# A change to a kernel

A Trainium2 kernel in raw Bass. Each change is traced through the code before it is run; then its result is given, and at the end why.

## The inputs

From the reference program:

~~~python
D_MODEL = 1024
BATCH = 1
SEQ = 256
DEPTH = 2
CHUNK = 64
Q_BLOCK = 128
N_MIXERS = 3
EPS = 1e-6
RET_HEADS = 4
RET_DK = D_MODEL
RET_DV = 2 * D_MODEL
RET_HK = RET_DK // RET_HEADS
RET_HV = RET_DV // RET_HEADS
RET_IN = 2 * RET_DK + 2 * RET_DV
ROPE_BASE = 10000.0
FOX_HEADS = 16
FOX_HD = 64
FOX_W = FOX_HEADS * FOX_HD
FOX_IN = 4 * FOX_W + FOX_HEADS
FOX_FORGET_BIAS = 2.0
GLA_HEADS = 4
GLA_DK = D_MODEL // 2
GLA_DV = D_MODEL
GLA_HK = GLA_DK // GLA_HEADS
GLA_HV = GLA_DV // GLA_HEADS
GLA_RANK = 16
GLA_TAU = 16.0
GLA_IN = 2 * GLA_DK + 2 * GLA_DV + GLA_RANK
MAX_POS_OFFSET = 100000
DEEPNORM_ALPHA = (2.0 * DEPTH) ** 0.25
DEEPNORM_BETA = (8.0 * DEPTH) ** -0.25
LN_EPS = 1e-5
NEG_INF = -1e30
CONV_KERNEL = 31
SHORT_KERNEL = 3
NSA_HEADS = 16
NSA_KV_HEADS = 4
NSA_GROUP = NSA_HEADS // NSA_KV_HEADS
HEAD_DIM = D_MODEL // NSA_HEADS
CMP_BLOCK = 32
CMP_STRIDE = 16
SLC_BLOCK = 64
SLC_TOP_N = 16
SLC_FORCED_LOCAL = 2
FORCE_BONUS = 1e4
WINDOW = 512
NSA_QBLK = 64
def setup_inputs(seed=0):
    out = dict(first_inputs(seed))
    for name, value in second_inputs(seed + 1).items():
        if name != "x":
            out[name + "_2"] = value
    return out
def setup_inputs(seed=0):
    import zlib
    import numpy as np
    out = dict(_drawn_inputs(seed))
    spreads = {}
    factors = {'norm_g': 3.479,
     'fox_b_f': 3.172,
     'fox_q_gain': 8.0,
     'fox_k_gain': 8.0,
     'final_g': 48.484,
     'conf_b_dw_2': 36.952,
     'conf_ln_g_2': 93.876,
     'conf_ln_b_2': 109.505}
    for name, (base, spread) in spreads.items():
        noise = np.random.default_rng([zlib.crc32(name.encode()), seed]).standard_normal(out[name].shape)
        drawn = base * np.exp(spread * noise) if base else spread * noise
        out[name] = __import__('jax').numpy.asarray(drawn.astype(out[name].dtype))
    for name, factor in factors.items():
        out[name] = (out[name] * factor).astype(out[name].dtype)
    return out
~~~

## The kernel

This version passes the check below. Parts that the changes do not touch are left out, as marked.

~~~python
from contextlib import ExitStack
import numpy as np
import concourse.bass as bass
from concourse import mybir
F32 = mybir.dt.float32
I32 = mybir.dt.int32
ACT = mybir.ActivationFunctionType
ALU = mybir.AluOpType
AX = mybir.AxisListType
P = 128
D = 1024
KB = D // P
T = 256
NT = T // P
CHUNK = 64
RH, RHK, RHV = 4, 256, 512
RV = RH * RHV
FH, FD = 16, 64
# ... lines 19 to 29 left out
RMS_EPS = 1e-6
LN_EPS = 1e-5
ALPHA = float((2.0 * 2) ** 0.25)
BIG = 1e30
RING = 3
UNITS = 4
MOD_BUFS = 5
COLS = 512
ROWS = 4
# ... lines 39 to 46 left out
V_C, V_NORM, V_CB, V_CG, V_CBETA, V_SC = 0, 1, 3, 4, 5, 6
V_DW = V_SC + STAPS
NVEC = V_DW + TAPS
REGION = 15360
C_IDENT, C_TRI, C_ONES = 0, 128, 256
# ... lines 52 to 65 left out
    half = RHK // 2
# ... lines 67 to 89 left out
PLAN = weight_plan()
CHUNK_AT = {key: n for n, key in enumerate(PLAN)}
PRE = len(PLAN)
# ... lines 93 to 99 stand in the diff
    g += [("mod_cols", 1, "D")] + [("ret_s", h, "D") for h in range(2)]
    g += [("ret_g", i, "A") for i in range(4, 6)] + [("ret_s", h, "D") for h in range(2, RH)]
    g += [("ret_o", i, "D") for i in range(4)]
    g += [("ret_g", i, "A") for i in range(6, 8)]
    g += [("ret_o", i, "D") for i in range(4, 8)]
    g += [("ret_uT", i, "S") for i in range(8)]
# ... lines 106 to 113 stand in the diff
    for i in range(FH + 3):
        if i < FH:
            g += [("fox_s", i, "D")]
        if 2 <= i < FH + 2:
            g += [("fox_pT", i - 2, "A")]
# ... lines 119 to 142 left out
BANKS = bank_plan()
BANK_AT = {(name, i): n for n, (name, i, _) in enumerate(BANKS)}
NBANK = 8
EMPTIER = {"A": "A", "D": "D", "S": "D"}
def emptied_by(n):
    who = EMPTIER[BANKS[n][2]]
    return who, sum(EMPTIER[b[2]] == who for b in BANKS[:n + 1])
# ... lines 150 to 160 left out
PRE_UNITS_COUNTED = sum(unit_counted(u) for u in range(2 * PRE))
def unit_bank(u):
    name, i = PLAN[u // 2]
# ... lines 164 to 171 stand in the diff
def build(nc, t, out):
    ctx = ExitStack()
    with ctx:
        def sb(name, shape, dt=F32):
            return ctx.enter_context(nc.sbuf_tensor(name, shape, dt))
        def sem(name):
            return ctx.enter_context(nc.semaphore(name))
        ring = sb("ring", [P, RING, ROWS * D])
        F32R = mybir.dt.float32r
        units_at = nc.sbuf_base
        units = sb("units", [P, UNITS, 2, ROWS * D // 2], F32R)
        mod_first = nc.alloc_sbuf_tensor_at("mod_first", [P, MOD_BUFS, 3 * D], F32, offset=units_at)
# ... lines 184 to 190 stand in the diff
        fence = sb("fence", [P, REGION])
        const = sb("const", [P, C_END])
        vec = sb("vec", [P, KB, NVEC])
        c_act = sb("c_act", [P, KB])
        in_scale = sb("in_scale", [P, KB])
        in_shift = sb("in_shift", [P, KB])
# ... lines 197 to 203 stand in the diff
        cum = sb("cum", [P, NT, FH])
        mx = sb("mx", [P, 2, 2])
        rsum = sb("rsum", [P, 2, 2])
        rinv = sb("rinv", [P, 2, 2])
        sumsq = sb("sumsq", [P, NT])
# ... lines 209 to 220 left out
        def region(at, *shape):
            n = int(np.prod(shape))
            v = R[:, at:at + n]
            if len(shape) == 2:
                return v.rearrange("p (a b) -> p a b", a=shape[0])
            if len(shape) == 3:
                return v.rearrange("p (a b c) -> p a b c", a=shape[0], b=shape[1])
            return v
        ident = const[:, C_IDENT:C_IDENT + P]
# ... lines 230 to 235 left out
        xn = region(0, NT, D)
# ... lines 237 to 245 left out
        acc = region(12288, 3 * D)
        decay = region(12288, RH, T)
        dec_p = region(13312, 2, 3 * P)
        half_rows = region(3072, 2, 512)
# ... lines 250 to 260 stand in the diff
        prob = region(13056, 2, 384)
        probT = region(13824, 4, 384)
        u_pad = region(0, KB, TAPS - 1 + T)
# ... lines 264 to 270 left out
        final_row = region(14336, D)
# ... lines 272 to 283 left out
        e_acc = region(7168, NT, D)
# ... lines 285 to 289 left out
        out_g = gate[:, :]
        out_b = region(13312, D)
# ... lines 292 to 297 left out
        acc_seeded = sem("acc_seeded")
# ... lines 299 to 301 left out
        small_loaded = sem("small_loaded")
        bf_loaded = sem("bf_loaded")
# ... lines 304 to 310 left out
        affine_low = sem("affine_low")
# ... lines 312 to 317 left out
        emptied = {"A": sem("bank_emptied_by_scalar"), "D": sem("bank_emptied_by_vector")}
        c_ready = sem("c_ready")
        acc_clear = sem("acc_clear")
        sumsq_ready = sem("sumsq_ready")
        root_asked = sem("root_asked")
        root_ready = sem("root_ready")
        xn_ready = sem("xn_ready")
# ... lines 325 to 330 left out
        logf_in = sem("logf_in")
# ... lines 332 to 353 left out
        gate_emptied = sem("gate_emptied")
        up_emptied = sem("up_emptied")
# ... lines 356 to 359 left out
        vector_step = sem("vector_step")
# ... lines 361 to 396 left out
        def unit_parts(n, half):
            size = ROWS * D // 2
            src = ring[:, n % RING, half * size:(half + 1) * size]
            dst = [units[:, (2 * n + half) % UNITS, i, :] for i in range(2)]
# ... lines 401 to 428 left out
        def sweeps(eng, body, before=None):
# ... lines 430 to 443 left out
        def _(sp):
# ... lines 445 to 460 left out
            for n in range(PRE):
                if n >= RING:
                    sp.wait_ge(unit_ready, 2 * (n - RING) + 2)
                dst, src = pre_load(n)
# ... lines 465 to 468 left out
            def expert(e, q, more, number):
                for j in range(PER_EXPERT):
                    sp.wait_ge(unit_ready, e * (2 * PER_EXPERT) + 2 * (PRE + j - RING) + 2)
                    if j < 2 * PAIRS:
                        w = t["moe_w_gate_2"] if j % 2 == 0 else t["moe_w_up_2"]
                        src = w[0].rearrange("e (k p) n -> e p k n", p=P)[
                            bass.ds(e - number * NE, 1), :, :, (j // 2) * COLS:(j // 2 + 1) * COLS]
                        dst = as_cols(ring[:, (PRE + j) % RING], KB)
                    else:
                        r = (j - 2 * PAIRS) * ROWS
                        src = t["moe_w_down_2"][0].rearrange("e (r p) n -> e p r n", p=P)[
                            bass.ds(e - number * NE, 1), :, r:r + ROWS, :]
                        dst = as_rows(ring[:, (PRE + j) % RING], ROWS)
                    sp.dma_start(dst, src.rearrange("o p k n -> (o p) k n")).then_inc(slot_filled[(PRE + j) % RING], 16)
# ... lines 483 to 488 left out
        def _(pe):
            mm = nc.tensor.matmul
            def take_bank(name, i):
                n = BANK_AT[name, i]
                if n >= NBANK:
                    who, count = emptied_by(n - NBANK)
                    pe.wait_ge(emptied[who], count)
                return psum[:, n % NBANK, :]
            def wait_emptied(name, i):
                who, count = emptied_by(BANK_AT[name, i])
                pe.wait_ge(emptied[who], count)
# ... lines 500 to 506 left out
            def transpose_in(name, src, ready=None):
                banks = [take_bank(name, g) for g in range(4)]
                for tt in range(NT):
                    if ready is not None:
                        ready(tt)
                    for g in range(4):
                        for j in range(2):
                            last = nc.tensor.transpose(banks[g][:, j * T + tt * P:j * T + (tt + 1) * P],
# ... lines 515 to 521 stand in the diff
                    w = unit(n, half, lambda a: as_cols(a, 4))
# ... lines 523 to 528 stand in the diff
                            last.then_inc(bank_filled, 1)
                    if half == 0:
                        last.then_inc(weights_used, 1)
            def feature_chunk(name, i, ready=None):
# ... lines 533 to 580 left out
            def modulation_columns(i):
# ... lines 582 to 586 left out
                for m in range(2 * KB):
                    last = mm(b[:, m:m + 1], acc[:, m * P:(m + 1) * P], ones[:, 0:1], start=True, stop=True)
                last.then_inc(bank_filled, 1)
            def modulation_gate(i):
                for half in range(2):
# ... lines 592 to 599 stand in the diff
                    feature_chunk(name, c, (lambda g: pe.wait_ge(affine_low, g + 1)) if (name, c) == ("ret_q", 0) else None)
            for c in range(4):
                token_chunk("ret_v", c)
# ... lines 603 to 609 left out
            def ret_read(h):
# ... lines 611 to 613 left out
                mm(b, p[:, 0:P], rv[:, 0, cols_h], start=True, stop=True).then_inc(bank_filled, 1)
                b = take_bank("ret_o", 2 * h + 1)
                mm(b, p[:, P:2 * P], rv[:, 0, cols_h], start=True, stop=False)
                mm(b, p[:, 2 * P:3 * P], rv[:, 1, cols_h], start=False, stop=True).then_inc(bank_filled, 1)
# ... lines 618 to 620 left out
            wait_emptied("ret_k", RH - 1)
# ... lines 622 to 632 left out
            for h in range(RH):
                pe.wait_ge(ret_u_ready, 2 * (h + 1))
                for g in range(2 * h, 2 * h + 2):
                    b = take_bank("ret_uT", g)
                    for j in range(2):
                        for tt in range(NT):
                            last = nc.tensor.transpose(b[:, j * T + tt * P:j * T + (tt + 1) * P],
                                                       rg[:, tt, (2 * g + j) * P:(2 * g + j + 1) * P], ident)
                    last.then_inc(bank_filled, 1)
# ... lines 642 to 648 stand in the diff
                for k in range(KB):
                    f = b[:, 2 * tt * FH:2 * (tt + 1) * FH]
# ... lines 651 to 659 stand in the diff
                feature_chunk("fox_g", c)
            pe.wait_ge(logf_ready, 1)
            b = take_bank("fox_cum", 0)
            mm(b[:, 0:FH], tri, logf[:, 0, :], start=True, stop=True)
            mm(b[:, FH:2 * FH], ones, logf[:, 0, :], start=True, stop=False)
            mm(b[:, FH:2 * FH], tri, logf[:, 1, :], start=False, stop=True)
            mm(b[0:FH, P:2 * P], logf[:, 0, :], tri, start=True, stop=True)
            mm(b[0:FH, 2 * P:3 * P], logf[:, 0, :], ones, start=True, stop=False)
            mm(b[0:FH, 2 * P:3 * P], logf[:, 1, :], tri, start=False, stop=True).then_inc(bank_filled, 1)
            wait_emptied("fox_q", 3)
            transpose_in("fox_qT", fq_tok)
            wait_emptied("fox_k", 3)
# ... lines 672 to 681 stand in the diff
            def fox_turn(h):
                b = take_bank("fox_pT", h)
                pe.wait_ge(probs_ready, h + 1)
                for j in range(3):
                    last = nc.tensor.transpose(b[:, j * P:(j + 1) * P], prob[:, h % 2, j * P:(j + 1) * P], ident)
# ... lines 687 to 696 left out
            for i in range(FH + 3):
                if i < FH:
                    if i % 4 == 0:
                        wait_emptied("fox_qT", i // 4)
# ... lines 701 to 768 left out
            def wide_product(e, q, j):
# ... lines 770 to 773 left out
                for half in range(2):
                    w = expert_unit(e, q, j, half, lambda a: as_cols(a, 4))
                    for k in range(4):
                        kk = 4 * half + k
# ... lines 778 to 833 left out
        def _(act):
            act.dma_start(x[:, :, :], t["x"][0].rearrange("(t p) d -> p t d", p=P)).then_inc(x_loaded, 16)
            act.dma_start(pos_i, t["positions"][0:1, :].to_broadcast([P, T])).then_inc(pos_loaded, 16)
            act.dma_start(wf[:, :, :], cols(w_fox, 4 * D, FH)).then_inc(small_loaded, 16)
            act.dma_start(w_router[:, :, :], cols(t["moe_w_router_2"][0], 0, NE)).then_inc(small_loaded, 16)
            for j in range(2):
                act.dma_start(gains[j * FD:(j + 1) * FD, 0:1], t["fox_q_gain"].rearrange("a d -> d a")
                              ).then_inc(small_loaded, 16)
                act.dma_start(gains[j * FD:(j + 1) * FD, 1:2], t["fox_k_gain"].rearrange("a d -> d a")
                              ).then_inc(small_loaded, 16)
            def bank(name, i):
                n = BANK_AT[name, i]
                act.wait_ge(bank_filled, n + 1)
                return psum[:, n % NBANK, :]
            def pairs(b):
                return b.rearrange("p (j n) -> p j n", j=2)
            def wait_emptied(name, i):
                who, count = emptied_by(BANK_AT[name, i])
                act.wait_ge(emptied[who], count)
            split = [0]
            def highs_until(n):
                for m in range(split[0], n + 1):
                    act.wait_ge(slot_filled[m % RING], 16 * (m // RING + 1))
                    parts = used_units(m)
                    for half, narrow in parts:
                        if 2 * m + half >= UNITS:
                            act.wait_ge(*released(2 * m + half - UNITS))
                        src, dst = unit_parts(m, half)
                        if narrow:
                            src, dst = narrow(src), [narrow(d) for d in dst]
                        nc.scalar.copy(dst[0], src).then_inc(unit_high, 3 - len(parts))
                split[0] = max(split[0], n + 1)
            def square_rows(junk, ready=None):
# ... lines 867 to 875 stand in the diff
                    n = 4 * i + g
                    if n >= 2:
                        act.wait_ge(affine_low, n - 1)
                    for j in range(2):
                        k = 2 * g + j
                        last = nc.scalar.activation(affine_t[:, 2 * (g % 2) + j, :], b[:, j, :], ACT.Identity,
                                                    scale=in_scale[:, k:k + 1], bias=in_shift[:, k:k + 1])
                    last.then_inc(emptied["A"], 1)
            def high_in(name, dst, n=4):
                for g in range(n):
                    nc.scalar.copy(dst[:, 2 * g:2 * g + 2, :], pairs(bank(name, g))).then_inc(bank_high, 1)
            act.wait_ge(x_loaded, 16)
            square_rows(xn)
            wait_emptied("vecs", 0)
            nc.scalar.activation(c_act[:, :], vec[:, :, V_C], ACT.Silu).then_inc(c_ready, 1)
            act.wait_ge(small_loaded, 6 * 16)
            nc.scalar.copy(wf_r[:, :, 0:FH], wf[:, :, :]).then_inc(wf_ready, 1)
# ... lines 893 to 897 left out
            wait_emptied("mod_cols", 0)
# ... lines 899 to 903 left out
            wait_emptied("ret_k", RH - 1)
            for c in range(4):
                for tt in range(NT):
                    nc.scalar.copy(rv[:, tt, c * 512:(c + 1) * 512], bank("ret_v", 2 * c + tt)
                                   ).then_inc(emptied["A"], 1)
                highs_until(CHUNK_AT["ret_v", c] + 2)
            act.wait_ge(mod_used, 2 * KB)
            for c in range(4):
# ... lines 912 to 914 left out
                if c == 1:
                    act.wait_ge(bank_filled, BANK_AT["mod_cols", 1] + 1)
                    act.dma_start(decay, t["decay"].rearrange("p (h n) -> p h n", h=RH)).then_inc(decay_loaded, 16)
# ... lines 918 to 920 left out
            square_rows(xn1, lambda tt: wait_emptied("ret_y", 2 * tt + 1))
            affine(1)
            highs_until(CHUNK_AT["ret_out", 3] + 2)
            for s, name in enumerate(("fox_q", "fox_k")):
                for c in range(2):
                    for tt in range(NT):
# ... lines 927 to 931 left out
                        nc.scalar.activation(fsq[:, n % 2, :], b, ACT.Square).then_inc(fox_sq, 1)
                    highs_until(CHUNK_AT[name, c] + 2)
                if s == 0:
                    act.wait_ge(logf_in, 1)
                    nc.scalar.activation(logf_t[:, 1, :], logf_t[:, 1, :], ACT.Exp).then_inc(scalar_step, 1)
                    act.wait_ge(scalar_step, 1)
                    nc.scalar.activation(logf_t[:, 1, :], logf_t[:, 1, :], ACT.Ln, bias=1.0).then_inc(logf_mid, 1)
            for c in range(2):
                for tt in range(NT):
                    nc.scalar.copy(fv[:, tt, c * 512:(c + 1) * 512], bank("fox_v", 2 * c + tt)
                                   ).then_inc(emptied["A"], 1)
                highs_until(CHUNK_AT["fox_v", c] + 2)
            for c in range(2):
                for g in range(2 * c, 2 * c + 2):
                    nc.scalar.activation(fgT[:, 2 * g:2 * g + 2, :], pairs(bank("fox_g", g)), ACT.Silu
                                         ).then_inc(emptied["A"], 1)
# ... lines 948 to 955 stand in the diff
                    if i >= 2:
                        act.wait_ge(bank_filled, BANK_AT["fox_pT", i - 2] + 1)
                    nc.scalar.activation(prob[:, i % 2, 0:P], logits[:, i % 2, 0:P], ACT.Exp,
                                         bias=mx[:, i % 2, 0:1], accum_out=rsum[:, i % 2, 0:1])
                    nc.scalar.activation(prob[:, i % 2, P:3 * P], logits[:, i % 2, P:3 * P], ACT.Exp,
                                         bias=mx[:, i % 2, 1:2], accum_out=rsum[:, i % 2, 1:2]).then_inc(probs_exp, 1)
                if i >= 2:
                    h = i - 2
                    if h >= 4:
                        act.wait_ge(bank_filled, BANK_AT["fox_o", (h - 4) // 2] + 1)
                    nc.scalar.copy(probT[:, h % 4, :], bank("fox_pT", h)[:, 0:3 * P]).then_inc(emptied["A"], 1)
            highs_until(CHUNK_AT["fox_out", 1] + 1)
            wait_emptied("fox_o", KB - 1)
            act.dma_start(final_row, t["final_g"].to_broadcast([P, D])).then_inc(final_loaded, 16)
            square_rows(xn1, lambda tt: wait_emptied("fox_y", 2 * tt + 1))
            def load_rows(g, b):
                act.dma_start(rows_gb[:, 0, :], g.to_broadcast([P, D])).then_inc(rows_loaded, 16)
                act.dma_start(rows_gb[:, 1, :], b.to_broadcast([P, D])).then_inc(rows_loaded, 16)
            act.wait_ge(x_ready, NT)
            load_rows(t["ln_mix_g_2"][0:1, :], t["ln_mix_b_2"][0:1, :])
            def diagonal(n):
                k8, k = TENSOR_TAPS[n]
                nc.scalar.activation(diags[:, n % DIAGS, :], ident, ACT.Identity,
                                     scale=vec[:, k8, V_DW + k:V_DW + k + 1]).then_inc(diag_ready, 1)
            def take_taps(k8):
                nc.scalar.activation(conv[:, k8, :], bank("conf_taps", k8)[:, 0:T], ACT.Identity,
                                     bias=vec[:, k8, V_CB:V_CB + 1]).then_inc(emptied["A"], 1)
            high_in("x2T", xr[:, 0])
            highs_until(CHUNK_AT["fox_out", 1] + 2)
            for c in range(2):
                for i in range(2):
                    nc.scalar.activation(half_gate[:, c, 2 * i:2 * i + 2, :], pairs(bank("conf_g", 2 * c + i)), ACT.Tanh,
                                         scale=0.5).then_inc(emptied["A"], 1)
# ... lines 989 to 1002 left out
            for g in range(4):
# ... lines 1004 to 1007 left out
                for j in range(2):
                    k = 2 * g + j
                    last = nc.scalar.activation(tmp[:, j, :], b[:, j, :], ACT.Silu,
                                                scale=vec[:, k, V_CG:V_CG + 1], bias=vec[:, k, V_CBETA:V_CBETA + 1])
# ... lines 1012 to 1058 left out
            def expert(e, q, more, number):
# ... lines 1060 to 1064 left out
                for c in range(PAIRS):
# ... lines 1066 to 1069 left out
                    act.wait_ge(up_emptied, e * PAIRS + c + 1)
                    nc.scalar.activation(e_s[:, (q * PAIRS + c) % 2, :], psum[:, 4 + (q * 2 * PAIRS + 2 * c) % 4, :],
                                         ACT.Silu).then_inc(gate_emptied, 1)
# ... lines 1073 to 1088 left out
            sweeps(act, expert, start_second)
        @block.gpsimd
        def _(pool):
# ... lines 1092 to 1108 stand in the diff
        def _(dve):
            v = nc.vector
            steps = [0]
            def step(ins):
                steps[0] += 1
                ins.then_inc(vector_step, 1)
                dve.wait_ge(vector_step, steps[0])
            def bank(name, i):
                n = BANK_AT[name, i]
                dve.wait_ge(bank_filled, n + 1)
                return psum[:, n % NBANK, :]
            def pairs(b):
                return b.rearrange("p (j n) -> p j n", j=2)
            def wait_emptied(name, i):
                who, count = emptied_by(BANK_AT[name, i])
                dve.wait_ge(emptied[who], count)
# ... lines 1125 to 1127 left out
            def lows_until(n):
                for m in range(split[0], n + 1):
                    parts = used_units(m)
                    for half, narrow in parts:
                        dve.wait_ge(unit_high, 2 * m + half + 3 - len(parts))
                        src, dst = unit_parts(m, half)
                        if narrow:
                            src, dst = narrow(src), [narrow(d) for d in dst]
                        low(dst[1], src, dst[0]).then_inc(unit_ready, 3 - len(parts))
                split[0] = max(split[0], n + 1)
            def low_in(name, dst, n=4):
                for g in range(n):
                    dve.wait_ge(bank_high, high_count(BANK_AT[name, g]))
# ... lines 1141 to 1143 left out
            def ask_root(name, src, scale, eps):
                n = ROOTS.index(name)
                w = ROOT_WIDTH.get(name, NT)
                v.tensor_scalar(root_in[:, n % 2, 0:w], src, scale, eps, ALU.mult, ALU.add).then_inc(root_asked, 1)
            def root(name):
                n = ROOTS.index(name)
                dve.wait_ge(root_ready, n + 1)
                return root_out[:, n % 2, :]
# ... lines 1152 to 1170 left out
            v.memset(acc, 0.0).then_inc(acc_clear, 1)
            v.tensor_copy(vec[:, :, :].rearrange("p k n -> p (k n)"), bank("vecs", 0)[:, 0:KB * NVEC]
                          ).then_inc(emptied["D"], 1)
            def modulation_first(k):
                if k == 0:
                    dve.wait_ge(acc_seeded, 16)
# ... lines 1177 to 1182 left out
            def modulation(n):
                k, half = n // 2, n % 2
                if n == 0:
                    dve.wait_ge(acc_seeded, 32)
                dve.wait_ge(mod_filled[half], 16 * (n // 2 + 1))
                a = acc[:, half * 1536:(half + 1) * 1536]
                if n >= 2:
# ... lines 1190 to 1201 stand in the diff
                v.tensor_copy(in_shift[:, :], b[:, 0:KB]).then_inc(emptied["D"], 1)
                wait_emptied("mod_cols", i)
            def split_affine(i):
                for g in range(4):
# ... lines 1206 to 1208 left out
                    low(xr[:, 1, 2 * g:2 * g + 2, :], a, high).then_inc(affine_low, 1)
# ... lines 1210 to 1214 left out
            def gated_residual(name):
                for i in range(4):
                    xi = x[:, i // 2, (i % 2) * 512:(i % 2 + 1) * 512]
                    step(v.tensor_tensor(y_tmp[:, i % 2, :], bank(name, i), gate[:, (i % 2) * 512:(i % 2 + 1) * 512],
# ... lines 1219 to 1225 stand in the diff
            dve.wait_ge(wf_ready, 1)
            v.tensor_tensor(wf_r[:, :, FH:2 * FH], wf[:, :, :], wf_r[:, :, 0:FH].bitcast(F32), ALU.subtract
                            ).then_inc(wf_ready, 1)
            lows_until(0)
# ... lines 1230 to 1233 left out
            v.memset(acc, 0.0).then_inc(acc_clear, 1)
# ... lines 1235 to 1256 left out
            def ret_decay(h):
# ... lines 1258 to 1260 left out
                if h >= 2:
                    dve.wait_ge(bank_filled, BANK_AT["ret_o", 2 * (h - 2) + 1] + 1)
# ... lines 1263 to 1267 left out
            ret_decay(0)
            ret_decay(1)
            lows_until(CHUNK_AT["ret_g", 2] + 2)
# ... lines 1271 to 1278 stand in the diff
                step(last)
                for tt in range(NT):
# ... lines 1281 to 1288 left out
                wait_emptied("ret_g", 2 * h + 1)
                for tt in range(NT):
                    g = rg[:, tt, h * RHV:(h + 1) * RHV]
# ... lines 1292 to 1317 stand in the diff
                    v.tensor_reduce(head_sq[:, n % 2, :], fsq[:, n % 2, :].rearrange("p (h d) -> p h d", d=FD),
                                    AX.X, ALU.add).then_inc(fox_sq_used, 1)
                    dve.wait_ge(fox_sq_used, n + 1)
                    ask_root(f"{key}{i}", head_sq[:, n % 2, :], 1.0 / FD, RMS_EPS)
                    r = root(f"{key}{i}")[:, 0:8].unsqueeze(2).to_broadcast([P, 8, FD])
                    v.tensor_tensor(dst[:, tt, c * 512:(c + 1) * 512].rearrange("p (h d) -> p h d", d=FD),
                                    b.rearrange("p (h d) -> p h d", d=FD), r, ALU.mult).then_inc(emptied["D"], 1)
# ... lines 1325 to 1329 left out
            v.scalar_tensor_tensor(logf[:, :, :].rearrange("p t h -> p (t h)"), f, 0.0, logf_t[:, 1, :],
                                   ALU.min, ALU.subtract).then_inc(logf_ready, 1)
            unit_heads("fox_k", "fk", fk_tok, 1)
            for key in (("fox_v", 0), ("fox_v", 1), ("fox_g", 0)):
# ... lines 1334 to 1340 stand in the diff
            for i in range(FH + 3):
                if i < FH:
                    b = bank("fox_s", i)
# ... lines 1344 to 1362 left out
                if i >= 4 and i % 2 == 0:
                    g = (i - 4) // 2
                    u = fgT[:, g, :]
                    step(v.tensor_tensor(u, bank("fox_o", g)[:, 0:T], u, ALU.mult))
                    step(v.tensor_copy(fuT[0][:, g, :], u))
# ... lines 1368 to 1379 stand in the diff
            lows_until(CHUNK_AT["fox_out", 1] + 2)
            step(v.memset(u_pad[:, :, 0:TAPS - 1], 0.0))
# ... lines 1382 to 1385 left out
            def tap(i, k):
                if i == CONV_BY_VECTOR - 1 and k < CONV_SHARED:
                    return
                if k == 0:
                    ins = v.tensor_scalar(conv[:, i, :], u_pad[:, i, 0:T], vec[:, i, V_DW:V_DW + 1],
                                          vec[:, i, V_CB:V_CB + 1], ALU.mult, ALU.add)
                else:
# ... lines 1393 to 1396 left out
                    ins = v.scalar_tensor_tensor(conv[:, i, :], u_pad[:, i, k:k + T], vec[:, i, V_DW + k:V_DW + k + 1],
                                                 conv[:, i, :], ALU.mult, ALU.add)
                if k == TAPS - 1:
                    ins.then_inc(conv_ready, 1)
                else:
                    ins.then_inc(vector_step, 1)
# ... lines 1403 to 1405 left out
            for c in range(2):
                lows_until(CHUNK_AT["conf_g", c] + 2)
                for g in range(2 * c, 2 * c + 2):
                    wait_emptied("conf_g", g)
                    v.scalar_tensor_tensor(u_pad[:, 2 * g:2 * g + 2, TAPS - 1:], half_gate[:, c, 2 * (g % 2):2 * (g % 2) + 2, :],
                                           1.0, pairs(bank("conf_a", g)), ALU.add, ALU.mult).then_inc(emptied["D"], 1)
# ... lines 1412 to 1437 left out
            for g in range(4):
                wait_emptied("conf_nT", g)
                step(v.tensor_copy(conf_uT[0][:, 2 * g:2 * g + 2, :], pairs(conf_t[:, g % 2, :])))
                low(conf_uT[1][:, 2 * g:2 * g + 2, :], pairs(conf_t[:, g % 2, :]), conf_uT[0][:, 2 * g:2 * g + 2, :]
                    ).then_inc(conf_low, 1)
            lows_until(CHUNK_AT["conf_out", 1] + 1)
            def layer_norm(name, n, y, z, g_row=rows_gb[:, 0, :], b_row=rows_gb[:, 1, :]):
# ... lines 1445 to 1457 stand in the diff
                    ask_root(f"{name}_{tt}", meanvar[:, tt, 1:2], 1.0, LN_EPS)
                    if tt == 0:
                        dve.wait_ge(rows_loaded, 32 * n)
                    step(v.scalar_tensor_tensor(z[:, tt, :], z[:, tt, :], meanvar[:, tt, 0:1], g_row, ALU.subtract, ALU.mult))
                    r = root(f"{name}_{tt}")
                    v.scalar_tensor_tensor(x[:, tt, :], z[:, tt, :], r[:, 0:1], b_row, ALU.mult, ALU.add).then_inc(x_ready, 1)
                dve.wait_ge(x_ready, NT * (n + 1))
# ... lines 1465 to 1471 stand in the diff
            lows_until(CHUNK_AT["conf_out", 1] + 2)
            for c in range(6):
                lows_until(CHUNK_AT["ffn_gate", c] + 2)
                for i in range(2 * c, min(2 * c + 2, FB // 2)):
# ... lines 1476 to 1481 left out
                    low(ffn_h[1][:, 2 * i:2 * i + 2, :], pairs(h), ffn_h[0][:, 2 * i:2 * i + 2, :]).then_inc(ffn_low, 1)
# ... lines 1483 to 1488 left out
            for c in range(2):
                lows_until(CHUNK_AT["sc_c", c] + 2)
                for g in range(2 * c, 2 * c + 2):
                    wait_emptied("sc_c", g)
                    v.tensor_tensor(ch[:, 2 * g:2 * g + 2, STAPS - 1:], sc_c[:, c, 2 * (g % 2):2 * (g % 2) + 2, :],
                                    pairs(bank("sc_h", g)), ALU.mult).then_inc(emptied["D"], 1)
# ... lines 1495 to 1529 left out
            v.tensor_tensor(rt[:, CH], rt[:, OH1], rt[:, OH2], ALU.add).then_inc(mask_ready, 1)
# ... lines 1531 to 1537 left out
            step(v.tensor_tensor(gate_of[:, :, :].rearrange("p e t -> p t e"), rt[:, C], rt[:, LG2], ALU.add))
            b = bank("rank", 0)
            step(v.tensor_tensor(rt[:, C], b[:, 0:NT * NE].rearrange("p (t e) -> p t e", t=NT), rt[:, CH], ALU.mult))
            step(v.memset(slot_of[:, :, :], -1.0))
# ... lines 1542 to 1549 stand in the diff
                ins.then_inc(turn_emptied, 1)
            dve.wait_ge(turn_emptied, 2)
            v.tensor_copy(big[:, 0:1], b[0:1, 0:1]).then_inc(emptied["D"], 1)
            dve.wait_ge(emptied["D"], ALL_EMPTIED["D"])
            dve.wait_ge(scatter_emptied, 1)
            dve.wait_ge(up_emptied, 2)
            dve.wait_ge(gate_emptied, 2)
            def low_unit(e, q, j):
                for half in range(2):
                    dve.wait_ge(unit_high, e * (2 * PER_EXPERT) + 2 * (PRE + j) + half + 1)
                    dst, src = expert_unit_parts(q, j, half, 1)
                    low(dst, src, expert_unit_parts(q, j, half, 0)[0]).then_inc(unit_ready, 1)
# ... lines 1562 to 1570 left out
            def expert(e, q, more, number):
# ... lines 1572 to 1577 left out
                for c in range(PAIRS):
# ... lines 1579 to 1581 left out
                    dve.wait_ge(gate_emptied, e * PAIRS + c + 3)
# ... lines 1583 to 1611 left out
            def start_second():
                v.tensor_scalar(slot_of[:, :, :], slot_of[:, :, :], float(P), None, ALU.subtract).then_inc(over_done, 1)
# ... lines 1614 to 1616 left out
                low_unit(NE, 0, 1)
                gathered(NE, 0)
# ... lines 1619 to 1626 stand in the diff
        'ln_ffn_b_2', 'conf_w_in_2', 'conf_w_dw_2', 'conf_b_dw_2', 'conf_ln_g_2', 'conf_ln_b_2', 'conf_w_out_2',
        'sc_w_in_2', 'sc_w_conv_2', 'sc_w_out_2', 'ffn_w_gate_2', 'ffn_w_up_2', 'ffn_w_down_2',
# ... lines 1629 to 1645 left out
~~~

## The check

Each version is built for the chip and then run in the instruction-level simulator with its race detector on. The run must end, and the outputs must be finite and agree with the reference within bounds. A version can fail by a data race, a semaphore race, a deadlock, NaN or inf, wrong values, a read of memory that it has not written, or a refusal by the build. The simulator fills memory that was never written with NaN and refuses most reads of bytes that still belong to an earlier tile. The race detector takes semaphore waits and drains, with what follows from them, as order. Queue order serves between TensorE's matmuls and transposes, except in the row-tile case below; on another engine it does not order a compute instruction's write after an earlier compute instruction's read, whatever the distance. It also counts as data races, when nothing orders them, two engines on one PSUM bank and 32-partition quadrant, reads included; two matmuls from different row tiles of one tiling mode into one bank and quadrant; and two Pool instructions in which different Q7 cores both read or both write the same 16 partitions, the cores being counted from each operand's start partition. A wait on an engine's compute instruction covers its earlier compute instructions. Most reads of SBUF or PSUM bytes last written under another tensor's name are refused, padding included.

## Change 1, to the kernel above

~~~diff
--- before.py
+++ after.py
@@ -93,7 +93,7 @@
 SWEEP = NE * PER_EXPERT
 assert PRE % 2 == 0 and SWEEP % 2 == 0 and SWEEP % RING == 0
 def bank_plan():
-    g = [("vecs", 0, "D"), ("mod_cols", 0, "D")] + [("x0T", i, "A") for i in range(4)]
+    g = [("vecs", 0, "D")] + [("x0T", i, "A") for i in range(4)] + [("mod_cols", 0, "D")]
     g += [("mod_gate", i, "D") for i in range(2)]
     g += [("ret_q", i, "D") for i in range(RH)] + [("ret_k", i, "D") for i in range(RH)]
     g += [("ret_v", i, "A") for i in range(8)] + [("ret_g", i, "A") for i in range(4)]
@@ -106,8 +106,8 @@
     g += [("ret_y", i, "D") for i in range(4)]
     g += [("mod_gate", 2 + i, "D") for i in range(2)]
     g += [("x1T", i, "A") for i in range(4)]
-    g += [("fox_f", 0, "D")]
-    g += [("fox_q", i, "D") for i in range(4)] + [("fox_k", i, "D") for i in range(4)]
+    g += [("fox_q", 0, "D"), ("fox_q", 1, "D"), ("fox_f", 0, "D"), ("fox_q", 2, "D"), ("fox_q", 3, "D")]
+    g += [("fox_k", i, "D") for i in range(4)]
     g += [("fox_v", i, "A") for i in range(4)] + [("fox_g", i, "A") for i in range(4)]
     g += [("fox_cum", 0, "D")]
     g += [("fox_qT", i, "A") for i in range(4)] + [("fox_kT", i, "D") for i in range(4)]
@@ -164,8 +164,8 @@
     if name in OUT_BANKS:
         return BANK_AT[OUT_BANKS[name], 3]
     return BANK_AT[name, min(2 * i + 1, FB // 2 - 1) if name.startswith("ffn") else 2 * i + 1]
-ROOTS = (["rms0"] + [f"ret{h}" for h in range(RH)] + ["rms1"] + [f"fq{i}" for i in range(4)]
-         + [f"fk{i}" for i in range(4)] + ["final", "conf"]
+ROOTS = (["rms0_0", "rms0_1"] + [f"ret{h}" for h in range(RH)] + ["rms1_0", "rms1_1"] + [f"fq{i}" for i in range(4)]
+         + [f"fk{i}" for i in range(4)] + ["final_0", "final_1", "conf"]
          + [f"{name}{tt}" for name in ("mix0_", "ffn0_", "mix1_", "out_") for tt in range(NT)])
 ROOT_WIDTH = {**{f"fq{i}": 8 for i in range(4)}, **{f"fk{i}": 8 for i in range(4)},
               **{name: 1 for name in ROOTS if "_" in name}}
@@ -184,7 +184,7 @@
         x = sb("x", [P, NT, D])
         xr_at = nc.sbuf_base
         xr = sb("xr", [P, 2, KB, T], F32R)
-        X = nc.alloc_sbuf_tensor_at("X", [P, D], F32, offset=xr_at)
+        X = nc.alloc_sbuf_tensor_at("X", [P, (KB + 1) * T], F32, offset=xr_at)
         region_at = nc.sbuf_base
         R = nc.alloc_sbuf_tensor_at("R", [P, REGION], F32, offset=region_at)
         H = nc.alloc_sbuf_tensor_at("H", [P, 2 * FB * T], F32R, offset=region_at)
@@ -197,7 +197,7 @@
         wf_r = sb("wf_r", [P, KB, 2 * FH], F32R)
         w_router = sb("w_router", [P, KB, NE])
         gains = sb("gains", [P, 2])
-        qk_gain = sb("qk_gain", [P, 1])
+        qk_gain = sb("qk_gain", [P, 2])
         bf_row = sb("bf_row", [P, FH])
         logf = sb("logf", [P, NT, FH])
         logf_t = sb("logf_t", [P, 2, NT * FH])
@@ -250,11 +250,12 @@
         ruT = split_region(0, RV // P, T)
         y_tmp = region(10240, 2, 512)
         wf = region(7424, KB, FH)
-        ncumT = X[0:FH, 0:T]
+        ncumT = X[:, 0:T]
         xn1 = region(8192, NT, D)
         fq_tok, fk_tok = region(0, NT, D), region(2048, NT, D)
         fv, fgT = region(4096, NT, D), region(6144, KB, T)
-        fqT, fkT = region(8192, KB, T), region(10240, KB, T)
+        fkT = region(10240, KB, T)
+        fqT = [region(8192, KB, T), X[:, T:T + KB * T].rearrange("p (k t) -> p k t", k=KB)]
         fuT = split_region(0, KB, T)
         fsq = region(12288, 2, 512)
         logits = region(12288, 2, 384)
@@ -515,7 +516,7 @@
                                                        src[:, tt, (2 * g + j) * P:(2 * g + j + 1) * P], ident)
                         if tt == NT - 1:
                             last.then_inc(bank_filled, 1)
-            def token_chunk(name, i):
+            def token_chunk(name, i, ready=None):
                 n = CHUNK_AT[name, i]
                 banks = [take_bank(name, NT * i + tt) for tt in range(NT)]
                 for half in range(2):
@@ -523,6 +524,8 @@
                     for tt in range(NT):
                         for k in range(4):
                             kk = 4 * half + k
+                            if ready is not None and tt == 0 and k % 2 == 0:
+                                ready(kk // 2)
                             left = [xr[:, h, kk, tt * P:(tt + 1) * P] for h in range(2)]
                             last = product(banks[tt], left, [a[:, k, :] for a in w], kk == 0, kk == KB - 1)
                         if half == 1:
@@ -592,8 +595,8 @@
                     b = take_bank("mod_gate", 2 * i + half)
                     mm(b, ones, acc[:, 2 * D + half * 512:2 * D + (half + 1) * 512], start=True, stop=True
                        ).then_inc(bank_filled, 1)
+            transpose_in("x0T", xn, lambda tt: pe.wait_ge(xn_ready, tt + 1))
             modulation_columns(0)
-            transpose_in("x0T", xn, lambda tt: pe.wait_ge(xn_ready, tt + 1))
             modulation_gate(0)
             for name in ("ret_q", "ret_k"):
                 for c in range(2):
@@ -642,7 +645,7 @@
             out_product("ret_out", ruT, RV // P, lambda g: wait_emptied("ret_uT", g))
             modulation_gate(1)
             transpose_in("x1T", xn1, lambda tt: pe.wait_ge(xn_ready, NT + tt + 1))
-            pe.wait_ge(affine_low, 8)
+            token_chunk("fox_q", 0, lambda g: pe.wait_ge(affine_low, 4 + g + 1))
             b = take_bank("fox_f", 0)
             pe.wait_ge(wf_ready, 2)
             for tt in range(NT):
@@ -651,9 +654,9 @@
                     mm(f, xr[:, 0, k, tt * P:(tt + 1) * P], wf_r[:, k, :], start=(k == 0), stop=False)
                     last = mm(f[:, 0:FH], xr[:, 1, k, tt * P:(tt + 1) * P], wf_r[:, k, 0:FH], start=False, stop=(k == KB - 1))
             last.then_inc(bank_filled, 1)
-            for name in ("fox_q", "fox_k"):
-                for c in range(2):
-                    token_chunk(name, c)
+            token_chunk("fox_q", 1)
+            token_chunk("fox_k", 0)
+            token_chunk("fox_k", 1)
             for c in range(2):
                 token_chunk("fox_v", c)
             for c in range(2):
@@ -672,10 +675,10 @@
             transpose_in("fox_kT", fk_tok)
             def fox_scores(h):
                 b = take_bank("fox_s", h)
-                part, blk = FD * (h % 2), h // 2
-                pick = ident[0:FH, h:h + 1].to_broadcast([FH, P])
+                blk = h // 2
+                pick = ident[:, h:h + 1].to_broadcast([P, P])
                 for tt, lo, n in ((0, 0, P), (1, P, T)):
-                    mm(b[:, lo:lo + n], fqT[part:part + FD, blk, tt * P:(tt + 1) * P], fkT[part:part + FD, blk, 0:n],
+                    mm(b[:, lo:lo + n], fqT[h % 2][:, blk, tt * P:(tt + 1) * P], fkT[:, blk, 0:n],
                        start=True, stop=False)
                     last = mm(b[:, lo:lo + n], pick, ncumT[:, 0:n], start=False, stop=True)
                 last.then_inc(bank_filled, 1)
@@ -867,9 +870,8 @@
                 for tt in range(NT):
                     if ready is not None:
                         ready(tt)
-                    last = nc.scalar.activation(junk[:, tt, :], x[:, tt, :], ACT.Square, scale=float(D) ** -0.5,
-                                                accum_out=sumsq[:, tt:tt + 1])
-                last.then_inc(sumsq_ready, 1)
+                    nc.scalar.activation(junk[:, tt, :], x[:, tt, :], ACT.Square, scale=float(D) ** -0.5,
+                                         accum_out=sumsq[:, tt:tt + 1]).then_inc(sumsq_ready, 1)
             def affine(i):
                 for g in range(4):
                     b = pairs(bank(f"x{i}T", g))
@@ -948,8 +950,10 @@
                 if c == 0:
                     highs_until(CHUNK_AT["fox_g", c] + 2)
             for g in range(4):
-                nc.scalar.activation(fqT[:, 2 * g:2 * g + 2, :], pairs(bank("fox_qT", g)), ACT.Identity,
-                                     scale=qk_gain[:, 0:1]).then_inc(emptied["A"], 1)
+                for odd in range(2):
+                    last = nc.scalar.activation(fqT[odd][:, 2 * g:2 * g + 2, :], pairs(bank("fox_qT", g)), ACT.Identity,
+                                                scale=qk_gain[:, odd:odd + 1])
+                last.then_inc(emptied["A"], 1)
             for i in range(FH + 2):
                 if i < FH:
                     act.wait_ge(logits_ready, i + 1)
@@ -1092,17 +1096,14 @@
             pool.dma_start(bf_row[:, :], t["fox_b_f"].to_broadcast([P, FH])).then_inc(bf_loaded, 16)
             nc.gpsimd.memset(neg_half[:, :], -0.5).then_inc(gpsimd_step, 1)
             pool.wait_ge(gpsimd_step, 1)
+            pool.wait_ge(acc_clear, 1)
+            pool.dma_start(acc[0:1, :], t["mod_b"][0:1, :]).then_inc(acc_seeded, 16)
             for n, name in enumerate(ROOTS):
-                if name in ("rms0", "ret0"):
-                    i = int(name == "ret0")
-                    if i == 0:
-                        pool.wait_ge(acc_clear, i + 1)
-                        pool.dma_start(acc[0:1, :], t["mod_b"][i:i + 1, :]).then_inc(acc_seeded, 16)
                 w = ROOT_WIDTH.get(name, NT)
                 pool.wait_ge(root_asked, n + 1)
                 nc.gpsimd.tensor_tensor(root_out[:, n % 2, 0:w], root_in[:, n % 2, 0:w], neg_half[:, 0:w], ALU.pow
                                         ).then_inc(root_ready, 1)
-                if name == "rms0":
+                if name == "rms0_1":
                     pool.wait_ge(acc_clear, 2)
                     pool.dma_start(acc[0:1, :], t["mod_b"][1:2, :]).then_inc(acc_seeded, 16)
         @block.vector
@@ -1190,12 +1191,13 @@
                     dve.wait_ge(mod_used, n - 1)
                 v.scalar_tensor_tensor(a, mod_w[:, half, :], c_act[:, k:k + 1], a, ALU.mult, ALU.add
                                        ).then_inc(mod_used, 1)
+            def rms(name, n, tt):
+                dve.wait_ge(sumsq_ready, NT * n + tt + 1)
+                ask_root(f"{name}_{tt}", sumsq[:, tt:tt + 1], 1.0, RMS_EPS)
+                return root(f"{name}_{tt}")[:, 0:1]
             def normalise(name, n, dst):
-                dve.wait_ge(sumsq_ready, n)
-                ask_root(name, sumsq[:, :], 1.0, RMS_EPS)
-                r = root(name)
                 for tt in range(NT):
-                    v.tensor_scalar(dst[:, tt, :], x[:, tt, :], r[:, tt:tt + 1], None, ALU.mult).then_inc(xn_ready, 1)
+                    v.tensor_scalar(dst[:, tt, :], x[:, tt, :], rms(name, n, tt), None, ALU.mult).then_inc(xn_ready, 1)
             def input_affine(i):
                 b = bank("mod_cols", i)
                 v.scalar_tensor_tensor(in_scale[:, :], b[:, KB:2 * KB], 1.0, vec[:, :, V_NORM + i], ALU.add, ALU.mult)
@@ -1219,7 +1221,7 @@
                                          ALU.mult))
                     v.tensor_tensor(xi, xi, y_tmp[:, i % 2, :], ALU.add).then_inc(emptied["D"], 1)
             wait_emptied("vecs", 0)
-            normalise("rms0", 1, xn)
+            normalise("rms0", 0, xn)
             angles()
             for k in range(KB):
                 modulation_first(k)
@@ -1271,8 +1273,6 @@
             ret_decay(2)
             ret_decay(3)
             for h in range(RH):
-                if h == 2:
-                    lows_until(CHUNK_AT["ret_g", 3] + 2)
                 b = [bank("ret_o", 2 * h + tt) for tt in range(NT)]
                 for tt in range(NT):
                     last = v.bn_stats(stats[:, tt, 0, :], b[tt])
@@ -1292,26 +1292,33 @@
                     v.tensor_tensor(g, g, half_rows[:, tt, :], ALU.mult).then_inc(ret_u_ready, 1)
                 dve.wait_ge(ret_u_ready, 2 * (h + 1))
             low_in("ret_uT", ruT, 8)
+            lows_until(CHUNK_AT["ret_g", 3] + 2)
             lows_until(CHUNK_AT["ret_out", 3] + 1)
             gated_residual("ret_y")
             gate_row(1)
-            normalise("rms1", 2, xn1)
+            normalise("rms1", 1, xn1)
             split_affine(1)
             lows_until(CHUNK_AT["ret_out", 3] + 2)
-            dve.wait_ge(small_loaded, 6 * 16)
-            dve.wait_ge(bf_loaded, 16)
             f = logf_t[:, 0, :]
-            f3 = f.rearrange("p (t h) -> p t h", t=NT)
-            b = bank("fox_f", 0)[:, 0:2 * NT * FH].rearrange("p (t j h) -> p t j h", t=NT, j=2)
-            step(v.tensor_tensor(f3, b[:, :, 0, :], bf_row[:, :].unsqueeze(1).to_broadcast([P, NT, FH]), ALU.add))
-            v.tensor_tensor(f3, f3, b[:, :, 1, :], ALU.add).then_inc(emptied["D"], 1)
-            wait_emptied("fox_f", 0)
-            v.scalar_tensor_tensor(logf_t[:, 1, :], f, -1.0, f, ALU.mult, ALU.min).then_inc(logf_in, 1)
-            step(v.tensor_tensor(qk_gain[:, :], gains[:, 0:1], gains[:, 1:2], ALU.mult))
-            step(v.tensor_scalar(qk_gain[:, :], qk_gain[:, :], float(FD) ** -0.5, None, ALU.mult))
+            def forget_gates():
+                dve.wait_ge(small_loaded, 6 * 16)
+                dve.wait_ge(bf_loaded, 16)
+                f3 = f.rearrange("p (t h) -> p t h", t=NT)
+                b = bank("fox_f", 0)[:, 0:2 * NT * FH].rearrange("p (t j h) -> p t j h", t=NT, j=2)
+                step(v.tensor_tensor(f3, b[:, :, 0, :], bf_row[:, :].unsqueeze(1).to_broadcast([P, NT, FH]), ALU.add))
+                v.tensor_tensor(f3, f3, b[:, :, 1, :], ALU.add).then_inc(emptied["D"], 1)
+                wait_emptied("fox_f", 0)
+                v.scalar_tensor_tensor(logf_t[:, 1, :], f, -1.0, f, ALU.mult, ALU.min).then_inc(logf_in, 1)
+                step(v.tensor_tensor(qk_gain[:, 0:1], gains[:, 0:1], gains[:, 1:2], ALU.mult))
+                step(v.tensor_scalar(qk_gain[:, 0:1], qk_gain[:, 0:1], float(FD) ** -0.5, None, ALU.mult))
+                v.tensor_copy(qk_gain[FD:P, 1:2], qk_gain[FD:P, 0:1])
+                v.memset(qk_gain[0:FD, 1:2], 0.0)
+                step(v.memset(qk_gain[FD:P, 0:1], 0.0))
             def unit_heads(name, key, dst, s):
                 for i in range(4):
                     n = 4 * s + i
+                    if n == 2:
+                        forget_gates()
                     b = bank(name, i)
                     tt, c = i % 2, i // 2
                     dve.wait_ge(fox_sq, n + 1)
@@ -1334,7 +1341,8 @@
                 lows_until(CHUNK_AT[key] + 2)
             b = bank("fox_cum", 0)
             v.tensor_copy(cum[:, :, :].rearrange("p t h -> p (t h)"), b[:, 0:NT * FH])
-            v.tensor_scalar(ncumT[:, :], b[0:FH, P:3 * P], -1.0, None, ALU.mult).then_inc(emptied["D"], 1)
+            step(v.memset(ncumT, 0.0))
+            v.tensor_scalar(ncumT[0:FH, :], b[0:FH, P:3 * P], -1.0, None, ALU.mult).then_inc(emptied["D"], 1)
             for g in range(4):
                 v.tensor_copy(fkT[:, 2 * g:2 * g + 2, :], pairs(bank("fox_kT", g))).then_inc(emptied["D"], 1)
             wait_emptied("fox_kT", 3)
@@ -1368,12 +1376,9 @@
                     low(fuT[1][:, g, :], u, fuT[0][:, g, :]).then_inc(emptied["D"], 1)
             lows_until(CHUNK_AT["fox_out", 1] + 1)
             gated_residual("fox_y")
-            dve.wait_ge(sumsq_ready, 3)
-            ask_root("final", sumsq[:, :], 1.0, RMS_EPS)
-            r = root("final")
             dve.wait_ge(final_loaded, 16)
             for tt in range(NT):
-                v.scalar_tensor_tensor(x[:, tt, :], x[:, tt, :], r[:, tt:tt + 1], final_row, ALU.mult, ALU.mult
+                v.scalar_tensor_tensor(x[:, tt, :], x[:, tt, :], rms("final", 2, tt), final_row, ALU.mult, ALU.mult
                                        ).then_inc(x_ready, 1)
             dve.wait_ge(x_ready, NT)
             low_in("x2T", xr_parts)
@@ -1445,13 +1450,11 @@
                 for tt in range(NT):
                     for half in range(2):
                         hs = slice(half * 512, (half + 1) * 512)
-                        src, tell = y(tt, half)
-                        ins = v.scalar_tensor_tensor(z[:, tt, hs], x[:, tt, hs], ALPHA, src, ALU.mult, ALU.add)
-                        if tell is None:
-                            step(ins)
-                        else:
-                            ins.then_inc(tell[0], 1)
-                            dve.wait_ge(tell[0], tell[1])
+                        if y is not None:
+                            src, count = y(tt, half)
+                            v.scalar_tensor_tensor(z[:, tt, hs], x[:, tt, hs], ALPHA, src, ALU.mult, ALU.add
+                                                   ).then_inc(emptied["D"], 1)
+                            dve.wait_ge(emptied["D"], count)
                         last = v.bn_stats(stats[:, tt, half, :], z[:, tt, hs])
                     step(last)
                     step(v.bn_aggr(meanvar[:, tt, :], stats[:, tt, :, :].rearrange("p a b -> p (a b)")))
@@ -1465,7 +1468,7 @@
             def from_banks(name):
                 def y(tt, half):
                     i = 2 * tt + half
-                    return bank(name, i), (emptied["D"], emptied_by(BANK_AT[name, i])[1])
+                    return bank(name, i), emptied_by(BANK_AT[name, i])[1]
                 return y
             layer_norm("mix0", 1, from_banks("conf_y"), region(8448, NT, D))
             low_in("x3T", xr_parts)
@@ -1542,8 +1545,8 @@
             v.tensor_scalar(slot_of[:, 0:NE, :].rearrange("p e t -> p t e"), rt[:, C], -1.0, None, ALU.add
                             ).then_inc(scatter_emptied, 1)
             for q in range(2):
-                v.memset(e_acc[:, q, 0:512], 0.0).then_inc(gate_emptied, 1)
-                v.memset(e_acc[:, q, 512:1024], 0.0).then_inc(up_emptied, 1)
+                v.tensor_scalar(e_acc[:, q, 0:512], x[:, q, 0:512], ALPHA, None, ALU.mult).then_inc(gate_emptied, 1)
+                v.tensor_scalar(e_acc[:, q, 512:1024], x[:, q, 512:1024], ALPHA, None, ALU.mult).then_inc(up_emptied, 1)
             for q in range(2):
                 step(v.tensor_reduce(big[:, q:q + 1], b[0:1, 2 * NE:3 * NE], AX.X, ALU.max))
                 ins = v.tensor_scalar(over[:, :], big[:, q:q + 1], float(P), None, ALU.is_gt)
@@ -1619,8 +1622,7 @@
             select(0, 0)
             gathered(0, 0)
             sweeps(dve, expert, start_second)
-            layer_norm("out", 4, lambda tt, half: (e_acc[:, tt, half * 512:(half + 1) * 512], None),
-                       region(0, NT, D), out_g, out_b)
+            layer_norm("out", 4, None, e_acc, out_g, out_b)
     return nc
 _INS = ['x', 'c', 'positions', 'mod_w', 'mod_b', 'norm_g', 'ret_w_in', 'ret_w_out', 'fox_w_in', 'fox_b_f',
         'fox_q_gain', 'fox_k_gain', 'fox_w_out', 'final_g', 'ln_mix_g_2', 'ln_mix_b_2', 'ln_ffn_g_2',
~~~

### Trace

1. The diff, in order.
- `bank_plan`: x0T moves before mod_cols; fox_f moves between fox_q 1 and fox_q 2.
- `ROOTS`: rms0, rms1 and final each become two width-1 names.
- `X` grows to `(KB + 1) * T` columns over `xr`; `qk_gain` becomes [P, 2].
- `ncumT` takes all partitions; `fqT` becomes two tensors, one in region 8192 and one in X.
- `token_chunk` takes `ready`; PE runs x0T before modulation_columns, and fox_q chunk 0 before fox_f.
- `fox_scores` contracts over 128 rows.
- `square_rows` increments `sumsq_ready` per row tile; ACT writes both fqT forms.
- Pool seeds acc before its loop, and the second time after rms0_1.
- DVE: `rms`, `normalise`, a later `lows_until` for ret_g 3, `forget_gates` called at n == 2, the qk_gain columns, an ncumT memset, the final norm, `layer_norm` with y None, and e_acc seeded with ALPHA*x.

2. Bank order at the start. vecs is 0, x0T 1 to 4, mod_cols 5, mod_gate 6 and 7. PE issues transpose_in, modulation_columns, modulation_gate, so `bank_filled` rises in that order. The D counts stay vecs 1, mod_cols 2. ret_q 0 at 8 needs vecs emptied; ret_q 1 at 9 needs x0T 0. ACT waits for mod_cols to be emptied, and PE reaches mod_cols without needing x0T emptied. No cycle there.

3. Fox bank order. With x1T at b to b+3: fox_q 0 b+4, fox_q 1 b+5, fox_f b+6, fox_q 2 b+7, fox_q 3 b+8. PE issues chunk 0, fox_f, chunk 1. DVE increments `emptied["D"]` for i = 0, 1, then in `forget_gates`, then for i = 2, 3. `wait_emptied("fox_f", 0)` therefore counts only increments already issued. ACT waits for `logf_in` after all four fox_q squares, and DVE emits it before the third head group. The order agrees on every engine.

4. The `ready` calls: at tt 0, kk = 0, 2, 4, 6 give waits on affine_low of 5, 6, 7, 8. Each covers blocks 2g and 2g+1, high and low. For tt 1 the same half has already waited. Is an xr block read early? No: in row tile 0 each wait precedes the products of its own two blocks, and both of a half's waits precede row tile 1.

5. Roots. The list grows by 3, and every name with "_" gets width 1. DVE asks in list order. At n it writes root_in slot n%2, whose earlier Pool read (n-2) is covered by DVE's wait for that root. Pool overwrites root_out slot n%2 only after root_asked n+1, and that ask comes after DVE's reader of n-2. `sumsq_ready` rises 1 to 6; `rms` waits for NT*n + tt + 1 with n = 0, 1, 2. In `normalise`, writing dst[:, 0] while ACT still writes junk[:, 1] touches disjoint rows. For final, x[:, 0] is overwritten only after ACT's square of it counted 5.

6. Pool seeding: acc_clear 1 precedes the first DMA as before, and acc_clear 2 the second, now after rms0_1 and before ret0. The order is kept.

7. The qk_gain writes, taken instruction by instruction in `forget_gates`:
`step(v.tensor_scalar(qk_gain[:, 0:1], qk_gain[:, 0:1], ...))` ends with a wait, so column 0 is complete.
`v.tensor_copy(qk_gain[FD:P, 1:2], qk_gain[FD:P, 0:1])` reads partitions 64 to 127 of column 0, with no increment and no wait.
`v.memset(qk_gain[0:FD, 1:2], 0.0)` writes partitions 0 to 63 of column 1, likewise with neither.
`step(v.memset(qk_gain[FD:P, 0:1], 0.0))` writes partitions 64 to 127 of column 0, exactly the bytes that the copy reads.
What orders the last memset after the copy's read? `step` issues its instruction first, then `ins.then_inc(vector_step, 1)` and `dve.wait_ge(vector_step, steps[0])`. That wait stands after the memset, not before it, and the copy carries no semaphore. Only queue order remains, and the check says that on an engine other than TensorE queue order does not order a compute instruction's write after an earlier compute instruction's read, whatever the distance. On the chip, the Trainium skill's VectorE page says that the DRAIN between Vector instructions is no data-visibility fence. It is a write-after-read data race on qk_gain, on every schedule.

8. Does another wait fall between? The lines are adjacent in one function, with no DVE wait or drain printed among them. Compare `gated_residual`: y_tmp slot 0 is rewritten at i = 2 after its reader at i = 0, but the `step` at i = 1 waits on a later instruction in between. No such wait exists for qk_gain.

9. Fox attention layout. X has 2304 columns inside xr's 4096, so it does not grow past xr. DVE writes ncumT after fox_cum is filled, so every PE read of xr for fox_v and fox_g is past; the memset covers all 128 rows and is followed by a wait, then rows 0 to 15 are written. ACT fills both fqT tensors under R and X before PE reads them, with the increment on the second. The zeroed gain rows remove the other head's half in the 128-row product. All operands have unit partition step, and starts at 0 or 64 are in line with the old code's slices. The values hold.

10. `lows_until(CHUNK_AT["ret_g", 3] + 2)` moves after low_in. `lows_until(CHUNK_AT["ret_g", 2] + 2)` already reaches ret_g 3 and ret_out 0, so PE's ret_g 3 has its weights; ret_out 1 is needed only after ret_uT. ACT's order around the high_in for ret_uT is in omitted lines.

11. e_acc starts as ALPHA*x and accumulates; `layer_norm` with z = e_acc reads it directly and waits through `step(last)` before normalising in place. The sum equals the old ALPHA*x + e_acc. The expert loop's final waits are not printed; the earlier form read the same bytes at the same place.

12. Forecast: bank order, root counts, layout and values hold on the printed lines. The one fault established is the unordered copy-then-memset on qk_gain column 0, partitions 64 to 127. It needs no particular schedule, and neither a build refusal nor a deadlock shows up ahead of it. A data race report is expected.

Verdict before the run: it fails with a data race (chance of passing: 4 in 100).

### Result

The version failed with a data race.

~~~text
RaceCondition: Single-core race (core 0)
WRITE(qk_gain) without proper synchronization with prior op READ(qk_gain) which is DVE instruction #214, but this WRITE is only synchronized with DVE instructions through #213.
Prior Instruction I-14888 : DVE TensorCopy wait:S[vector_step]>=42 out=[dt.float32@qk_gain_set+129:[[2, 64], [1, 1]]] in=[dt.float32@qk_gain_set+128:[[2, 64], [1, 1]]] 
Current Instruction I-14890 : DVE Memset out=[dt.float32@qk_gain_set+128:[[2, 64], [1, 1]]] mode=Const constant=0  update:S[vector_step]++1
~~~

## Trying a fix

Step 7 already found this fault. In the message the prior op, I-14888, DVE instruction #214, is the `tensor_copy` reading `qk_gain[FD:P, 0:1]`; I-14890 is the memset writing it, synchronized only through #213. A repair can put a wait on the copy, or a later DVE instruction, before that memset.

~~~diff
--- before.py
+++ after.py
@@ -1312,5 +1312,5 @@
                 step(v.tensor_tensor(qk_gain[:, 0:1], gains[:, 0:1], gains[:, 1:2], ALU.mult))
                 step(v.tensor_scalar(qk_gain[:, 0:1], qk_gain[:, 0:1], float(FD) ** -0.5, None, ALU.mult))
-                v.tensor_copy(qk_gain[FD:P, 1:2], qk_gain[FD:P, 0:1])
+                step(v.tensor_copy(qk_gain[FD:P, 1:2], qk_gain[FD:P, 0:1]))
                 v.memset(qk_gain[0:FD, 1:2], 0.0)
                 step(v.memset(qk_gain[FD:P, 0:1], 0.0))
~~~

`step` gives the copy its own `vector_step` increment and waits for it, so the read is over before `v.memset(qk_gain[FD:P, 0:1], 0.0)` is issued. The count in `steps` grows in program order and the wait needs nothing from another engine, so no deadlock comes from it. ScalarE's view of qk_gain is still covered by later increments. The remaining risk is a second fault that the first report hid, in the moved ret_g conversion, the fqT and X layout or the output norm. Chance of passing: 77 in 100.

The patched version passed the check.

The run confirms that one wait on the copy closes the reported race and that no second fault stood behind it in this check; the patched version was not run on a chip. The patch cures the fault with a real order. Wrapping `v.memset(qk_gain[0:FD, 1:2], 0.0)` in `step` would also do, since a wait on an engine's compute instruction covers its earlier compute instructions.

## Why change 1 failed

The deciding rule is the check's: on an engine other than TensorE, queue order does not order a compute instruction's write after an earlier compute instruction's read. Before the change `qk_gain` had one column, written by two instructions that each stood in a `step`, and no later instruction cleared a source that an unwaited copy was reading.

Harm on a chip was not tested by a run. The Trainium skill's VectorE page measures stale reads after a write without a semaphore and says one intervening op removes them; the race here is a write after a read. By that page's model of held instructions, a Vector instruction whose output starts in another quadrant than the last output into the same memory starts only when every earlier Vector instruction has finished. The copy's output starts at partition 64 and that of `v.memset(qk_gain[0:FD, 1:2], 0.0)` at partition 0, so under that model the copy would finish before the clear even without the patch. The check does not take this as order; the patch makes the order explicit with a semaphore.

The trace in hindsight. Step 7 decided it, and step 8 adds that no wait falls between; both hold. Step 10 rested on left-out lines for the chunk order and the `high_in` of `ret_uT`; step 11 left the expert loop's final waits open. Step 3's agreement between engines also leans on unprinted lines of the fox square loop. The patched version differs from the failing one only in the one wrapped copy, so under the simulator its pass settles the doubts on bank order, roots, the `fqT` layout and the seeding of `e_acc`.

To carry over. When a compute instruction on an engine other than TensorE overwrites bytes that an earlier compute instruction of that engine reads, check that a wait on the reader or on a later compute instruction of that engine, an explicit drain, or what follows from these through another engine's wait orders the write after the read. A copy whose source is then cleared is one such case. A helper that waits after its own instruction does not order that instruction after the earlier ones.
